# A change to a kernel

A Trainium2 kernel in Tile. Each change is traced through the code before it is run; then its result is given, and at the end why.

## The reference

~~~python
import jax, jax.numpy as jnp
from jax import lax
import numpy as np
D_MODEL = 2048
BATCH = 1
SEQ = 256
DEPTH = 1
CHUNK = 64
GLA_HEADS = 4
GLA_V = D_MODEL // 2
GLA_DV = GLA_V // GLA_HEADS
GLA_DK = GLA_DV // 2
GLA_QK = GLA_HEADS * GLA_DK
GLA_LOWRANK = 16
GLA_TAU = 16.0
CONV_WIDTH = D_MODEL // 2
CONV_K = 3
D_FF = 11 * D_MODEL // 4
EPS = 1e-6
SPLITS = (GLA_QK, GLA_QK, GLA_V, GLA_V, GLA_LOWRANK,
          CONV_WIDTH, CONV_WIDTH, CONV_WIDTH, D_MODEL, D_MODEL)
N_IN = sum(SPLITS)
kernel_name = "hybrid_gla_shortconv_convffn_adaln"
def rmsnorm(x, g):
    xf = x.astype(jnp.float32)
    y = xf * lax.rsqrt(jnp.mean(xf * xf, axis=-1, keepdims=True) + EPS)
    return (y * g.astype(jnp.float32)).astype(x.dtype)
def causal_dwconv(x, w):
    k = w.shape[0]
    s = x.shape[1]
    xp = jnp.pad(x, ((0, 0), (k - 1, 0), (0, 0)))
    y = w[0] * xp[:, 0:s]
    for i in range(1, k):
        y = y + w[i] * xp[:, i:i + s]
    return y
def gla_chunked(q, k, v, log_a):
    b, s, h, dk = q.shape
    dv = v.shape[-1]
    nc = s // CHUNK
    def to_chunks(t):
        return t.reshape(b, nc, CHUNK, h, t.shape[-1]).transpose(1, 0, 3, 2, 4)
    def step(state, inp):
        q_c, k_c, v_c, a_c = inp
        cum = jnp.cumsum(a_c, axis=2)
        cum_end = cum[:, :, -1:, :]
        k_dec = k_c * jnp.exp(cum_end - cum)
        state = (jnp.exp(cum_end[:, :, 0, :])[..., None] * state
                 + jnp.einsum('bhld,bhle->bhde', k_dec, v_c))
        o_c = jnp.einsum('bhld,bhde->bhle', q_c, state)
        return state, o_c
    s0 = jnp.zeros((b, h, dk, dv), jnp.float32)
    _, o = lax.scan(step, s0, (to_chunks(q), to_chunks(k), to_chunks(v), to_chunks(log_a)))
    return o.transpose(1, 0, 3, 2, 4).reshape(b, s, h, dv)
def token_mixer(h, w_in, w_a2, b_a2, gla_norm_g, w_out_gla, conv_mix_w, w_out_conv, w_o):
    bsz, s, _ = h.shape
    split_idx = [int(i) for i in np.cumsum(SPLITS)[:-1]]
    q, k, v, r, lr, cb, cc, cx, ga, gb = jnp.split(h @ w_in, split_idx, axis=-1)
    log_a = jax.nn.log_sigmoid((lr @ w_a2 + b_a2).astype(jnp.float32)) / GLA_TAU
    heads = lambda t, d: t.astype(jnp.float32).reshape(bsz, s, GLA_HEADS, d)
    o = gla_chunked(heads(q, GLA_DK) * (GLA_DK ** -0.5), heads(k, GLA_DK),
                    heads(v, GLA_DV), heads(log_a, GLA_DK))
    o = rmsnorm(o, gla_norm_g).astype(h.dtype).reshape(bsz, s, GLA_V)
    y_a = (o * jax.nn.silu(r)) @ w_out_gla
    y_b = (cb * causal_dwconv(cc * cx, conv_mix_w)) @ w_out_conv
    m = jax.nn.sigmoid(ga) * y_a + jax.nn.sigmoid(gb) * y_b
    return m @ w_o
def channel_mixer(h, w_up, ffn_conv_w, w_down):
    gate, up = jnp.split(h @ w_up, 2, axis=-1)
    return (jax.nn.gelu(causal_dwconv(gate, ffn_conv_w)) * up) @ w_down
def setup_inputs(seed: int = 0) -> dict:
    key = jax.random.key(seed)
    ks = jax.random.split(key, 16)
    nrm = lambda k, shape, scale: jax.random.normal(k, shape, jnp.float32) * scale
    return {
        "x": nrm(ks[0], (BATCH, SEQ, D_MODEL), 1.0),
        "c": nrm(ks[1], (BATCH, D_MODEL), 1.0),
        "w_ada": nrm(ks[2], (DEPTH, D_MODEL, 6 * D_MODEL), 0.5 * D_MODEL ** -0.5),
        "b_ada": nrm(ks[3], (DEPTH, 6 * D_MODEL), 0.01),
        "norm_g": 1.0 + nrm(ks[4], (DEPTH, 4, D_MODEL), 0.05),
        "w_in": nrm(ks[5], (DEPTH, D_MODEL, N_IN), D_MODEL ** -0.5),
        "w_a2": nrm(ks[6], (DEPTH, GLA_LOWRANK, GLA_QK), GLA_LOWRANK ** -0.5),
        "b_a2": nrm(ks[7], (DEPTH, GLA_QK), 0.1),
        "gla_norm_g": 1.0 + nrm(ks[8], (DEPTH, GLA_DV), 0.05),
        "w_out_gla": nrm(ks[9], (DEPTH, GLA_V, D_MODEL), GLA_V ** -0.5),
        "conv_mix_w": nrm(ks[10], (DEPTH, CONV_K, CONV_WIDTH), 0.5),
        "w_out_conv": nrm(ks[11], (DEPTH, CONV_WIDTH, D_MODEL), CONV_WIDTH ** -0.5),
        "w_o": nrm(ks[12], (DEPTH, D_MODEL, D_MODEL), D_MODEL ** -0.5),
        "w_up": nrm(ks[13], (DEPTH, D_MODEL, 2 * D_FF), D_MODEL ** -0.5),
        "ffn_conv_w": nrm(ks[14], (DEPTH, CONV_K, D_FF), 0.5),
        "w_down": nrm(ks[15], (DEPTH, D_FF, D_MODEL), D_FF ** -0.5),
    }
def reference(x, c, w_ada, b_ada, norm_g, w_in, w_a2, b_a2, gla_norm_g, w_out_gla,
              conv_mix_w, w_out_conv, w_o, w_up, ffn_conv_w, w_down):
    for l in range(DEPTH):
        mod = jax.nn.silu(c) @ w_ada[l] + b_ada[l]
        sh1, sc1, g1, sh2, sc2, g2 = [t[:, None, :] for t in jnp.split(mod, 6, axis=-1)]
        h = rmsnorm(x, norm_g[l, 0]) * (1.0 + sc1) + sh1
        y = token_mixer(h, w_in[l], w_a2[l], b_a2[l], gla_norm_g[l], w_out_gla[l],
                        conv_mix_w[l], w_out_conv[l], w_o[l])
        x = x + g1 * rmsnorm(y, norm_g[l, 1])
        h = rmsnorm(x, norm_g[l, 2]) * (1.0 + sc2) + sh2
        y = channel_mixer(h, w_up[l], ffn_conv_w[l], w_down[l])
        x = x + g2 * rmsnorm(y, norm_g[l, 3])
    return x
_drawn_inputs = setup_inputs
def setup_inputs(seed=0):
    import zlib
    import numpy as np
    out = dict(_drawn_inputs(seed))
    spreads = {}
    factors = {'b_ada': 3.39, 'b_a2': 7.13, 'gla_norm_g': 7.474}
    for name, (base, spread) in spreads.items():
        noise = np.random.default_rng([zlib.crc32(name.encode()), seed]).standard_normal(out[name].shape)
        drawn = base * np.exp(spread * noise) if base else spread * noise
        out[name] = __import__('jax').numpy.asarray(drawn.astype(out[name].dtype))
    for name, factor in factors.items():
        out[name] = (out[name] * factor).astype(out[name].dtype)
    return out
~~~

## The kernel

This version passes the check below. Parts that the changes do not touch are left out, as marked.

~~~python
from contextlib import ExitStack
import concourse.bass as bass
import concourse.tile as tile
from concourse import mybir
from concourse.masks import make_identity, make_lower_triangular
from concourse._compat import with_exitstack
F32 = mybir.dt.float32
F32R = mybir.dt.float32r
AF = mybir.ActivationFunctionType
ALU = mybir.AluOpType
AX = mybir.AxisListType
PSUM = bass.MemoryType.PSUM
P = 128
T = 256
D = 2048
KD = D // P
H = 4
DK = 128
DV = 256
LR = 16
CW = 1024
# ... lines 22 to 24 left out
TAU = 16.0
KT = 2
NC = 512
# ... lines 28 to 49 stand in the diff
        return pool.tile(list(shape), dt, tag=tag, bufs=bufs, name=f"{tag}_{count[0]}")
    def mm_banks():
        count[0] += 1
        return psum.tile([P, 2, 512], F32, tag="mm", bufs=3, name=f"mm_{count[0]}")
    def sm_bank():
        count[0] += 1
        return psum.tile([P, 512], F32, tag="sm", bufs=2, name=f"sm_{count[0]}")
    def t2(cols=512):
        return sb([P, cols], "t2", 4)
    def t1(cols=T):
        return sb([P, cols], "t1", T1)
    def f(ap):
        return ap.bitcast(F32)
    ident = sb([P, P], "ident")
# ... lines 64 to 66 left out
    eps = sb([P, 1], "eps")
# ... lines 68 to 71 left out
    sel = sb([P, 32], "sel")
    nc.vector.reduce_sum(sel, ident.rearrange("p (q m) -> p m q", q=4), axis=AX.X)
    sel2 = sb([P, 2, 32], "sel2")
# ... lines 75 to 106 stand in the diff
        r = sb([P, 2], "rs2", 2)
        nc.scalar.activation(r, src, AF.Sqrt, scale=1.0 / n, bias=eps)
        nc.vector.reciprocal(r, r)
        ps = sm_bank()
        for s in range(2):
            dg = t1(P)
# ... lines 113 to 139 stand in the diff
    bmod1 = sb([P, 2, KD], "bmod1")
    nc.vector.tensor_copy(bmod1[:, 0, :], b_col[:, 0:16])
    nc.vector.tensor_scalar_add(bmod1[:, 1, :], b_col[:, 16:32], 1.0)
    acc_s, cols_s = {}, {}
    folded = []
    def fold(acc):
        n = acc.shape[-1]
        tr = sb([P, CW], "raw", RAW_BUFS)[:, 0:n]
        nc.vector.transpose(tr, acc)
        part = sb([P, 32], "fold", 4)[:, 0:n // 32]
# ... lines 150 to 155 left out
    def sum_cols(s, lhs, rhs):
        a, b = SLICES[s]
        n = b - a
        first = s not in cols_s
        if first:
            cols_s[s] = sm_bank()
        for j in range(2):
            for q in range(n):
                nc.tensor.matmul(cols_s[s][:, n * j + q:n * j + q + 1], lhs[:, j, q * P:(q + 1) * P], rhs,
                                 start=first and j == 0 and q == 0, stop=False, skip_group_check=True)
    def make_h(s):
        with tc.high_priority():
            make_h_(s)
    def make_h_(s):
        a, b = SLICES[s]
        n = b - a
        first = s not in cols_s
        ps = sm_bank() if first else cols_s.pop(s)
# ... lines 174 to 177 left out
        for k in range(a, b):
            scale, bias = mod1[:, 1, k:k + 1], mod1[:, 0, k:k + 1]
# ... lines 180 to 189 left out
    class Chunk:
        def __init__(self, group, k0):
            self.g, self.k0 = group, k0
        def dma(self):
            g = self.g
            self.raw = sb([P, KT, NC], "raw", RAW_BUFS)
            r = g.row0 + self.k0 * P
            nc.sync.dma_start(
                self.raw, g.w[r:r + KT * P, g.n0:g.n0 + NC].rearrange("(t p) n -> p t n", p=P))
        def split(self):
            self.hi = sb([P, KT, NC], "whi", SPLIT_BUFS, F32R)
# ... lines 201 to 224 stand in the diff
                first_in_bank = first and (j % 2 == 0 or not self.pair)
# ... lines 226 to 282 stand in the diff
            self.state = None
        def dma(self):
            self.raw = sb([P, CW], "raw", RAW_BUFS)
            nc.sync.dma_start(self.raw, w_ada[0, self.k * P:(self.k + 1) * P, self.c0:self.c0 + CW])
        def split(self):
            if self.k == 0:
                gemv_acc[self.c0] = sb([P, CW], "acc", 1)
                nc.vector.tensor_scalar_mul(gemv_acc[self.c0], self.raw, sil[:, 0:1])
            else:
                a = gemv_acc[self.c0]
                nc.vector.scalar_tensor_tensor(
# ... lines 294 to 337 stand in the diff
            ch = stream[i]
# ... lines 339 to 354 stand in the diff
            pos[2] += 1
            if each and isinstance(ch, Chunk):
                each()
    hh = lambda k, n: h_hi[:, k, 0:n]
    hl = lambda k, n: h_lo[:, k, 0:n]
# ... lines 360 to 370 stand in the diff
            nc.scalar.mul(dst[:, a, :], pt[:, a, 0:T], w(0, a))
            for i in (1, 2):
                nc.vector.scalar_tensor_tensor(dst[:, a, :], pt[:, a, i:T + i], w(i, a), dst[:, a, :],
                                               op0=ALU.mult, op1=ALU.add)
# ... lines 375 to 378 left out
    def post_cx(g):
        def post(j, v):
            pt = padded()
            nc.vector.tensor_mul(pt[:, :, 2:], v, cc_t[g][:, 0, j:j + 2, :])
            conv(cc_t[g][:, 1, j:j + 2, :], pt, lambda i, a: cw(i, 4 * g + j + a))
        return post
    def split_pair(hi, lo, src):
        copy = nc.scalar.copy(hi, src)
        nc.vector.tensor_sub(lo, src, f(hi))
        return copy.ins
    def tiles(t, n=2):
        return t.rearrange("p (a t) -> p a t", a=n)
    def post_cb(g):
        def post(j, v):
            if not yb:
                yb["t"] = sb([P, 2, 8, T], "B", 1, F32R)
            t = tiles(t2())
            nc.vector.tensor_mul(t, v, cc_t[g][:, 1, j:j + 2, :])
# ... lines 397 to 442 stand in the diff
            while not done(g):
                yield
            d = t[:, 4 * g:4 * g + 4, :]
            nc.scalar.activation(d, d, AF.Sigmoid)
            yield
    def silus(t):
        for j in range(4):
            d = t[:, 2 * j:2 * j + 2, :]
            g = tiles(t2())
            nc.scalar.activation(g, d, AF.Sigmoid)
            nc.vector.tensor_mul(d, d, g)
            yield
    def post_ga(g):
        def post(j, v):
            if not ga_t:
                ga_t["t"] = sb([P, KD, T], "B")
            nc.scalar.copy(ga_t["t"][:, 4 * g + j:4 * g + j + 4, :], v)
            ga_t["done"] = g + 1
        return post
    dtot = sb([P, 16], "dtot")
    def gla_gates():
        w_lr_raw = sb([P, KD, LR], "t1", T1)
        w_a2b = sb([2 * LR + 1, 512], "t2", 4)
# ... lines 466 to 470 left out
        w2 = sb([P, KD, 2 * LR], "t2", 4, F32R)
# ... lines 472 to 474 left out
        ps = sm_bank()
        for k in range(KD):
            nc.tensor.matmul(ps[0:2 * LR, 0:T], w2[:, k, :], hh(k, T), start=k == 0, stop=False, skip_group_check=True)
            nc.tensor.matmul(ps[0:LR, 0:T], w2[:, k, 0:LR], hl(k, T), start=False, stop=k == KD - 1,
                             skip_group_check=True)
            if k % 4 == 3:
                yield
        lrT = sb([2 * LR + 1, T], "t1", T1)
# ... lines 483 to 513 left out
        ps = sm_bank()
        for s in range(2):
            for i in range(2):
                c4 = 2 * s + i
                for r in range(4):
                    nc.tensor.matmul(ps[32 * r:32 * r + 32, 4 * c4:4 * c4 + 4], sel2[:, i, :], parts_[s][:, r, :],
# ... lines 520 to 529 stand in the diff
            kv = [sm_bank(), sm_bank()]
            for c4 in range(4):
                s, half = c4 // 2, c4 % 2
                rows = slice(64 * half, 64 * half + 64)
                nc.tensor.matmul(kv[half][:, s * DV:(s + 1) * DV], kd[rows, s, h * DK:(h + 1) * DK],
                                 v[rows, s, h * DV:(h + 1) * DV], start=True, stop=True)
# ... lines 536 to 559 left out
            rs = t1()
            nc.scalar.activation(rs, pm[:, 0:T], AF.Sqrt, scale=1.0 / DV, bias=eps)
            nc.vector.reciprocal(rs, rs)
            yield
            o = t2()
# ... lines 565 to 571 stand in the diff
    m_t, y_t = {}, {}
    gg1 = sb([P, KD], "gg1")
    def post_ya(g):
        def post(j, v):
            if not m_t:
                m_t["hi"] = sb([P, KD, T + 2], "H1", 1, F32R)
                m_t["lo"] = sb([P, KD, T], "H2", 1, F32R)
            k = 4 * g + j
            t = tiles(t2())
            nc.vector.tensor_mul(t, v, ga_t["t"][:, k:k + 2, :])
            nc.vector.tensor_add(t, t, gb_t["t"][:, k:k + 2, :])
            split_pair(m_t["hi"][:, k:k + 2, 0:T], m_t["lo"][:, k:k + 2, :], t)
        return post
    ys = sb([P, 2, 4], "ys")
    r1 = sb([P, 2], "r1")
    rows = {}
    def to_rows(name, cols, tag, bufs, after):
        ps = sm_bank()
        nc.tensor.transpose(ps[0:KD, 0:P], cols, ident)
# ... lines 591 to 605 stand in the diff
            nc.scalar.activation(t2(), ps, AF.Square, accum_out=ys[:, s, i:i + 1])
        def post(ps):
            if not y_t:
                y_t["t"] = sb([P, 2, D], "A")
            for s in range(2):
                squares(s, ps[:, s, :])
            g = rows["g1"][:, n].rearrange("p (o n) -> p o n", o=1).to_broadcast([P, 2, 512])
            nc.vector.tensor_mul(y_t["t"][:, :, n], ps, g)
# ... lines 614 to 624 left out
    def cols_of(dst, add, mul, mod, half):
        def done(acc):
            part = fold(acc)
            hooks.setdefault(pos[1] + LAG, []).append(lambda: cols(part))
        def cols(part):
# ... lines 630 to 641 left out
    gemvs = []
    for mod, dst, add, mul in ((2, gg1, None, ng(1)), (4, s2, 1.0, ng(2)), (3, sh2, None, None)):
# ... lines 644 to 650 left out
    def merge(chunks, extra, every):
        got, n = [], 0.0
        for ch in chunks:
            got.append(ch)
            n += 1.0 / every
            while n >= 1.0 and extra:
# ... lines 657 to 688 stand in the diff
    ogh = lambda k, n: og["hi"][:, k, 0:n]
    ogl = lambda k, n: og["lo"][:, k, 0:n]
    for i in range(4):
        late += Feat(w_out_gla[0], 512 * i, 8, ogh, ogl, post_ya(i), per=2).chunks()
    mh = lambda k, n: m_t["hi"][:, k, 0:n]
    ml = lambda k, n: m_t["lo"][:, k, 0:n]
    for i in range(4):
# ... lines 696 to 704 stand in the diff
    xl = lambda k, n: xs["lo"][:, k, 0:n]
    r2 = {}
    act = {}
    gl = {}
    def normed(ps):
        b = sb([P, 2], "bias", 4)
# ... lines 711 to 714 left out
    def post_gate(g):
        def post(j, ps):
            if j == 0:
                gl[g] = sb([P, 4, T], "c4", 2)
            t, b = normed(ps)
            pt = padded()
            for a in range(2):
                nc.scalar.activation(pt[:, a, 2:], t[:, a, :], AF.Identity, bias=b[:, a:a + 1])
            cv = tiles(t2())
            conv(cv, pt, lambda i, a: fw(i, 4 * g + j + a))
            nc.scalar.activation(gl[g][:, j:j + 2, :], cv, AF.Gelu_apprx_tanh)
        return post
# ... lines 727 to 733 stand in the diff
                                               op0=ALU.add, op1=ALU.mult)
            split_pair(act[g][:, 0, j:j + 2, :], act[g][:, 1, j:j + 2, :], t)
        return post
    yp = {}
# ... lines 738 to 748 stand in the diff
            d = yp["t"][:, :, n]
            if part == 0:
                nc.scalar.copy(d, ps)
            else:
# ... lines 753 to 763 stand in the diff
    def finish(s):
# ... lines 765 to 776 stand in the diff
        for g in range(a, b):
            ffn += Feat(w_up[0], 512 * g, KD, xh, xl, post_gate(g), pair=False, cols=T + 2).chunks()
            ffn += Feat(w_up[0], FF + 512 * g, KD, xh, xl, post_up(g), pair=False, cols=T + 2).chunks()
        ah = lambda k, n, a=a: act[a + k // 4][:, 0, k % 4, 0:n]
# ... lines 781 to 787 stand in the diff
    bg = None
    def later_loads():
        v_3 = t2(2 * P)
# ... lines 791 to 794 left out
        for a in range(2):
            ps = sm_bank()
            nc.tensor.transpose(ps[:, 0:66], v_3[0:66, a * P:(a + 1) * P], ident[0:66, 0:66])
            nc.vector.tensor_copy(f_col[:, 66 * a:66 * (a + 1)], ps[:, 0:66])
# ... lines 799 to 807 stand in the diff
    def gla_then_gates():
        yield from gla_heads()
        yield from sigmoids(ga_t["t"], lambda g: ga_t["done"] > g)
# ... lines 811 to 817 stand in the diff
    pump(n_mixer - 4 - pos[2])
    warm(AF.Sqrt)
    pump(4)
    ssq2 = sb([P, 2, 4], "ssq2")
    with tc.high_priority():
        xs["hi"] = sb([P, KD, T + 2], "H1", 1, F32R)
        xs["lo"] = sb([P, KD, T], "H2", 1, F32R)
        nc.vector.tensor_copy(xs["hi"][:, :, T], sh2)
        nc.vector.tensor_sub(xs["hi"][:, :, T + 1], sh2, f(xs["hi"][:, :, T]))
# ... lines 827 to 840 stand in the diff
                    nc.scalar.mul(hi, x1, sc)
                    nc.vector.scalar_tensor_tensor(xs["lo"][:, k + a, :], x1, sc, f(hi),
                                                   op0=ALU.mult, op1=ALU.subtract)
# ... lines 844 to 850 stand in the diff
        nc.vector.reduce_sum(ssqr, ssq2, axis=AX.X)
        yield
        with tc.high_priority():
            r2["t"] = sb([P, T], "rms", 1)
            nc.scalar.copy(r2["t"], rstd(ssqr, D))
    bg = norm2()
    pump(1)
    pump(6, each=step_bg)
    run_all(bg)
    bg = None
    pump(stream.index(g2_at) + 4 - pos[2])
    bg = to_rows("g2", gg2, "B", 1, og["last"])
# ... lines 863 to 869 stand in the diff
    import numpy as _np
    import concourse.bacc as _bacc
    from concourse.bass_utils import run_bass_kernel_spmd as _run
    nc = _bacc.Bacc("TRN2", target_bir_lowering=False, num_devices=1)
    arrays, args = {}, []
    for name in _INS:
        a = _np.ascontiguousarray(inputs[name])
        arrays[f"in_{name}_dram"] = a
        args.append(nc.dram_tensor(f"in_{name}_dram", a.shape, mybir.dt.from_np(a.dtype), kind="ExternalInput").ap())
    args.append(nc.dram_tensor("out_dram", (1, T, D), F32, kind="ExternalOutput").ap())
# ... lines 880 to 883 left out
~~~

## The check

Each version is built for the chip and then run in the instruction-level simulator with its race detector on. The run must end, and the outputs must be finite and agree with the reference within bounds. A version can fail by a data race, a semaphore race, a deadlock, NaN or inf, wrong values, a read of memory that it has not written, or a refusal by the build. The simulator fills memory that was never written with NaN and refuses most reads of bytes that still belong to an earlier tile. Tile gives a tile its slot at its first write; tiles of one tag take their slots in the order in which the code first writes them, while other ready work may be reordered; a deadlock over slots is found when the kernel is built.

## Change 1, to the kernel above

~~~diff
--- before.py
+++ after.py
@@ -28,22 +28,25 @@
 C_Q, C_K, C_V, C_R, C_LR = 0, 512, 1024, 2048, 3072
 C_CB, C_CC, C_CX = 3088, 4112, 5136
 C_GA, C_GB = 6160, 8208
-RAW_BUFS, SPLIT_BUFS = 5, 4
-LOOK_SPLIT, LOOK_DMA = 4, 8
+RAW_BUFS, SPLIT_BUFS, LOOK_SPLIT, LOOK_DMA = 6, 4, 4, 10
 T1 = 4
-LEAD = 4
+G8 = 4
+SHARE_N = [14, 32, 32, 16]
+SHARE = [10, 30, 24, 12]
 LAG = 4
 HOLD = 3
-KEEP = 1
-SLICES = [(0, 4), (4, 8), (8, 12), (12, 16)]
-BURST, SPARE, AFTER, DELAY = 0, 3, 1, 2
-ON_PE = {(0, k) for k in (9, 11, 13)}
+KEEP = 0
+SLICES = [(0, 2), (2, 6), (6, 10), (10, 14), (14, 16)]
+SPARE, AFTER, DELAY = [4, 5, 5, 6], 6, 5
+PRE = 2
+ON_PE = {(0, i) for i in ()}
 @with_exitstack
 def hybrid_layer(ctx, tc, x, c, w_ada, b_ada, norm_g, w_in, w_a2, b_a2, gla_norm_g,
                  w_out_gla, conv_mix_w, w_out_conv, w_o, w_up, ffn_conv_w, w_down, out):
     nc = tc.nc
     pool = ctx.enter_context(tc.tile_pool(name="sb", bufs=1))
     psum = ctx.enter_context(tc.tile_pool(name="ps", bufs=1, space=PSUM))
+    dram = ctx.enter_context(tc.tile_pool(name="dram", bufs=1, space=bass.MemoryType.DRAM))
     count = [0]
     def sb(shape, tag, bufs=1, dt=F32):
         count[0] += 1
@@ -75,32 +78,32 @@
     nc.gpsimd.memset(sel2, 0.0)
     for i in range(2):
         nc.vector.tensor_copy(sel2[64 * i:64 * i + 64, i, :], sel[64 * i:64 * i + 64, :])
-    x_tok = sb([P, 2, D], "XF")
+    xin = {"t": sb([P, 2, D], "XF")}
     v_c = t2(P)
     nc.sync.dma_start(v_c[0:16, :], c.rearrange("b (r p) -> (b r) p", p=P))
     for s in range(2):
-        nc.sync.dma_start(x_tok[:, s, :], x[0, s * P:(s + 1) * P, :])
+        nc.sync.dma_start(xin["t"][:, s, :], x[0, s * P:(s + 1) * P, :])
     v_1 = t2(P)
-    nc.scalar.dma_start(v_1[0:96, :], b_ada.rearrange("l (r p) -> (l r) p", p=P))
+    nc.sync.dma_start(v_1[0:96, :], b_ada.rearrange("l (r p) -> (l r) p", p=P))
     v_2 = t2(P)
-    nc.scalar.dma_start(v_2[0:64, :], norm_g.rearrange("l n (r p) -> (l n r) p", p=P))
-    nc.scalar.dma_start(v_2[64:88, :], conv_mix_w.rearrange("l k (r p) -> (l k r) p", p=P))
-    nc.scalar.dma_start(v_2[88:90, :], gla_norm_g.rearrange("l (r p) -> (l r) p", p=P))
+    nc.sync.dma_start(v_2[0:64, :], norm_g.rearrange("l n (r p) -> (l n r) p", p=P))
+    nc.sync.dma_start(v_2[64:88, :], conv_mix_w.rearrange("l k (r p) -> (l k r) p", p=P))
+    nc.sync.dma_start(v_2[88:90, :], gla_norm_g.rearrange("l (r p) -> (l r) p", p=P))
     def to_cols(src, rows, tag):
         ps = sm_bank()
         nc.tensor.transpose(ps[:, 0:rows], src, ident[0:rows, 0:rows])
         t = sb([P, rows], tag)
         nc.vector.tensor_copy(t, ps[:, 0:rows])
         return t
+    def warm(func, src=eps):
+        nc.scalar.activation(sb([P, 1], "warm", 2), src, func)
+    warm(AF.Sigmoid)
     c_col = to_cols(v_c[0:16, :], 16, "ccol")
     sil = sb([P, KD], "sil")
-    nc.scalar.activation(sil, c_col, AF.Sigmoid)
+    sig = nc.scalar.activation(sil, c_col, AF.Sigmoid)
     nc.vector.tensor_mul(sil, sil, c_col)
-    b_col = to_cols(v_1[0:96, :], 96, "bcol")
-    p_col = to_cols(v_2[0:90, :], 90, "pcol")
-    ng = lambda i: p_col[:, 16 * i:16 * (i + 1)]
-    cw = lambda k, j: p_col[:, 64 + 8 * k + j:64 + 8 * k + j + 1]
-    gln = lambda i: p_col[:, 88 + i:89 + i]
+    with tc.issue_after(sig.ins):
+        warm(AF.Sqrt)
     f_col = sb([P, 132], "fcol")
     fw = lambda k, j: f_col[:, NFF * k + j:NFF * k + j + 1]
     def rstd(src, n):
@@ -113,27 +116,33 @@
             nc.vector.tensor_scalar_mul(dg, ident, r[:, s:s + 1])
             nc.tensor.matmul(ps[:, s * P:(s + 1) * P], ones, dg, start=True, stop=True)
         return ps[:, 0:T]
-    def warm(func):
-        nc.scalar.activation(sb([P, 1], "warm", 2), eps, func)
     def over(row, n):
         return row.rearrange("p (o t) -> p o t", o=1).to_broadcast([P, n, T])
     ssq = sb([P, 2], "ssq")
     for s in range(2):
-        junk = sb([P, D], "g8", 5)
-        nc.scalar.activation(junk, x_tok[:, s, :], AF.Square, accum_out=ssq[:, s:s + 1])
+        junk = sb([P, D], "g8", G8)
+        with tc.issue_after(sig.ins):
+            nc.scalar.activation(junk, xin["t"][:, s, :], AF.Square, accum_out=ssq[:, s:s + 1])
     r0 = sb([P, 2], "r0")
+    nc.scalar.activation(r0, ssq, AF.Sqrt, scale=1.0 / D, bias=eps)
+    nc.vector.reciprocal(r0, r0)
     xn = sb([P, KD, T], "B")
+    dg = []
     for s in range(2):
-        r = r0[:, s:s + 1]
-        nc.scalar.activation(r, ssq[:, s:s + 1], AF.Sqrt, scale=1.0 / D, bias=eps)
-        nc.vector.reciprocal(r, r)
-        xt = sb([P, D], "g8", 5)
-        nc.vector.tensor_scalar_mul(xt, x_tok[:, s, :], r)
-        for q in range(4):
-            ps = sm_bank()
-            for a in range(4):
-                nc.tensor.transpose(ps[:, a * P:(a + 1) * P], xt[:, (4 * q + a) * P:(4 * q + a + 1) * P], ident)
-            nc.scalar.copy(xn[:, 4 * q:4 * q + 4, s * P:(s + 1) * P], ps.rearrange("p (a t) -> p a t", a=4))
+        dg.append(t1(P))
+        nc.vector.tensor_scalar_mul(dg[s], ident, r0[:, s:s + 1])
+    for q in range(8):
+        ps = sm_bank()
+        for a in range(2):
+            for s in range(2):
+                nc.tensor.matmul(ps[:, a * T + s * P:a * T + (s + 1) * P],
+                                 xin["t"][:, s, (2 * q + a) * P:(2 * q + a + 1) * P], dg[s], start=True, stop=True)
+        nc.scalar.copy(xn[:, 2 * q:2 * q + 2, :], ps.rearrange("p (a t) -> p a t", a=2))
+    b_col = to_cols(v_1[0:96, :], 96, "bcol")
+    p_col = to_cols(v_2[0:90, :], 90, "pcol")
+    ng = lambda i: p_col[:, 16 * i:16 * (i + 1)]
+    cw = lambda k, j: p_col[:, 64 + 8 * k + j:64 + 8 * k + j + 1]
+    gln = lambda i: p_col[:, 88 + i:89 + i]
     h_hi = sb([P, KD, T + 2], "H1", 1, F32R)
     h_lo = sb([P, KD, T], "H2", 1, F32R)
     mod1 = sb([P, 2, KD], "mod1")
@@ -201,24 +210,30 @@
             nc.scalar.copy(self.hi, self.raw)
             self.lo = sb([P, KT, NC], "wlo", SPLIT_BUFS, F32R)
             nc.vector.tensor_sub(self.lo, self.raw, f(self.hi))
+        def prep(self):
+            self.g.prep(self)
         def mm(self):
             self.g.mm(self)
     class Feat:
-        def __init__(self, w, n0, kts, hi, lo, post, row0=0, pair=True, cols=T, segs=None, per=4, apart=False):
+        def __init__(self, w, n0, kts, hi, lo, post, row0=0, pair=True, cols=T, per=4, acc=None):
             self.w, self.n0, self.kts, self.hi, self.lo = w, n0, kts, hi, lo
             self.post, self.row0, self.pair, self.cols = post, row0, pair, cols
-            self.segs, self.per, self.apart = segs or [(0, kts)], per, apart
+            self.per, self.acc = per, acc
+            self.segs = SLICES if acc else [(0, kts)]
         def chunks(self):
             return [Chunk(self, k) for k in range(0, self.kts, KT)]
+        def view(self):
+            return self.ps[0].rearrange("p b (a t) -> p (b a) t", a=2)
+        def prep(self, ch):
+            if ch.k0 in [a for a, _ in self.segs]:
+                self.ps = [mm_banks() for _ in range(1 if self.pair else 2)]
+                if ch.k0:
+                    nc.scalar.copy(self.view(), self.acc())
         def mm(self, ch):
-            seg = [i for i, (a, b) in enumerate(self.segs) if a <= ch.k0 < b][0]
-            first, last = ch.k0 == self.segs[seg][0], ch.k0 + KT == self.segs[seg][1]
-            if first:
-                self.ps = [mm_banks() for _ in range(1 if self.pair and not self.apart else 2)]
+            first = ch.k0 == 0
+            last = ch.k0 + KT == self.kts
             for j in range(4):
-                if self.apart:
-                    dst = self.ps[j // 2][:, 0, (j % 2) * T:(j % 2 + 1) * T]
-                elif self.pair:
+                if self.pair:
                     dst = self.ps[0][:, j // 2, (j % 2) * T:(j % 2 + 1) * T]
                 else:
                     dst = self.ps[j // 2][:, j % 2, 0:self.cols]
@@ -226,57 +241,60 @@
                 for t in range(KT):
                     k = ch.k0 + t
                     n = slice(j * P, (j + 1) * P)
-                    end = last and t == KT - 1
+                    end = ch.k0 + KT in [b for _, b in self.segs] and t == KT - 1
                     for i, (w, m, cols) in enumerate((
                         (ch.hi, self.hi, self.cols), (ch.hi, self.lo, T), (ch.lo, self.hi, self.cols))):
                         nc.tensor.matmul(
                             dst[:, 0:cols], w[:, t, n], m(k, cols),
                             start=first_in_bank and t == 0 and i == 0, stop=end and i == 2,
                             skip_group_check=True)
-                if last and (not self.pair or self.apart) and j % 2:
-                    ps = self.ps[j // 2]
-                    self.post(j - 1, tiles(ps[:, 0, :]) if self.apart else ps)
-            if last and self.pair and not self.apart:
-                v = self.ps[0].rearrange("p b (a t) -> p (b a) t", a=2)
+                if last and not self.pair and j % 2:
+                    self.post(j - 1, self.ps[j // 2])
+            if last and self.pair:
                 for j in range(0, 4, self.per):
-                    if len(self.segs) > 1:
-                        self.post(j, v[:, j:j + self.per, :], seg)
-                    else:
-                        self.post(j, v[:, j:j + self.per, :])
+                    self.post(j, self.view()[:, j:j + self.per, :])
+            elif not last and ch.k0 + KT in [b for _, b in self.segs]:
+                nc.scalar.copy(self.acc(), self.view())
     class Tok:
-        def __init__(self, w, n0, kts, hi, lo, post, row0=0, segs=None, tail=False):
+        def __init__(self, w, n0, kts, hi, lo, post, row0=0, acc=None, tail=False, pre=None):
+            self.pre = pre
             self.w, self.n0, self.kts, self.hi, self.lo = w, n0, kts, hi, lo
-            self.post, self.row0, self.tail = post, row0, tail
-            self.segs = segs or [(0, kts)]
+            self.post, self.row0, self.tail, self.acc = post, row0, tail, acc
+            self.segs = SLICES if acc else [(0, kts)]
             self.held = []
         def chunks(self):
             return [Chunk(self, k) for k in range(0, self.kts, KT)]
-        def mm(self, ch):
-            seg = [i for i, (a, b) in enumerate(self.segs) if a <= ch.k0 < b][0]
-            first, last = ch.k0 == self.segs[seg][0], ch.k0 + KT == self.segs[seg][1]
-            if first:
+        def prep(self, ch):
+            if ch.k0 in [a for a, _ in self.segs]:
                 self.ps = mm_banks()
                 self.out = [mm_banks()[:, 0, :] if self.tail and s else self.ps[:, s, :] for s in range(2)]
-            self.held.append((ch, first, last))
+                if ch.k0:
+                    nc.scalar.copy(self.ps, self.acc())
+                elif self.pre:
+                    for s in range(2):
+                        nc.scalar.copy(self.out[s], self.pre()[:, s, :])
+        def mm(self, ch):
+            first, last = ch.k0 == 0 and not self.pre, ch.k0 + KT == self.kts
+            end = ch.k0 + KT in [b for _, b in self.segs]
+            self.held.append((ch, first, end))
             if self.tail and self.kts - HOLD * KT <= ch.k0 and not last:
                 return
             for s in range(2):
-                for c, first, last in self.held:
+                for c, first, end in self.held:
                     for t in range(KT):
                         k = c.k0 + t
                         for i, (m, w) in enumerate(((self.hi, c.hi), (self.hi, c.lo), (self.lo, c.hi))):
                             nc.tensor.matmul(
                                 self.out[s], m(k, T)[:, s * P:(s + 1) * P], w[:, t, :],
                                 start=first and t == 0 and i == 0,
-                                stop=last and t == KT - 1 and i == 2)
+                                stop=end and t == KT - 1 and i == 2, skip_group_check=True)
                 if last and self.tail:
                     self.post(s, self.out[s])
             self.held = []
             if last and not self.tail:
-                if len(self.segs) > 1:
-                    self.post(self.ps, seg)
-                else:
-                    self.post(self.ps)
+                self.post(self.ps)
+            elif end and not last:
+                nc.scalar.copy(self.acc(), self.ps)
     class Gemv:
         def __init__(self, mod, half, k, done):
             self.c0, self.k, self.done = mod * D + half * CW, k, done
@@ -294,44 +312,58 @@
                     a, self.raw, sil[:, self.k:self.k + 1], a, op0=ALU.mult, op1=ALU.add)
             if self.k == KD - 1:
                 self.done(gemv_acc.pop(self.c0))
+        def prep(self):
+            pass
         def mm(self):
             pass
     class Ada:
-        def __init__(self, s, k):
-            self.s, self.k = s, k
+        def __init__(self, s, i):
+            self.s, self.i = s, i
             a, b = SLICES[s]
             self.c0, self.n = a * P, (b - a) * P
+            self.nk = CW // (2 * self.n)
+            self.k0 = i * self.nk
+            self.last = self.k0 + self.nk == KD
         def dma(self):
-            self.raw = sb([P, 2, self.n], "raw", RAW_BUFS)
+            self.raw = sb([P, 2, self.nk, self.n], "raw", RAW_BUFS)
             for j in range(2):
-                nc.sync.dma_start(self.raw[:, j, :], w_ada[0, self.k * P:(self.k + 1) * P,
-                                                           j * D + self.c0:j * D + self.c0 + self.n])
+                c0 = j * D + self.c0
+                nc.sync.dma_start(self.raw[:, j], w_ada[0, self.k0 * P:(self.k0 + self.nk) * P, c0:c0 + self.n]
+                                  .rearrange("(t p) n -> p t n", p=P))
         def split(self):
-            s, k = self.s, self.k
-            if (s, k) not in ON_PE:
-                sc = sil[:, k:k + 1]
+            s = self.s
+            for t in range(self.nk):
+                if (s, self.i) in ON_PE:
+                    break
+                raw, sc = self.raw[:, :, t, :], sil[:, self.k0 + t:self.k0 + t + 1]
                 if s not in acc_s:
                     acc_s[s] = sb([P, 2, self.n], "c4", 2)
-                    nc.vector.tensor_scalar_mul(acc_s[s], self.raw, sc)
+                    nc.vector.tensor_scalar_mul(acc_s[s], raw, sc)
                 else:
                     a = acc_s[s]
-                    nc.vector.scalar_tensor_tensor(a, self.raw, sc, a, op0=ALU.mult, op1=ALU.add)
-            if k == KD - 1:
+                    nc.vector.scalar_tensor_tensor(a, raw, sc, a, op0=ALU.mult, op1=ALU.add)
+            if self.last:
                 with tc.high_priority():
                     acc_s[s] = fold(acc_s[s].rearrange("p j n -> p (j n)"))
+        def prep(self):
+            pass
         def mm(self):
             s = self.s
-            if (s, self.k) in ON_PE:
-                sum_cols(s, self.raw, sil[:, self.k:self.k + 1])
-            if self.k == KD - 1:
-                hooks.setdefault(pos[2] + (DELAY if s else 0), []).append(lambda: make_h(s))
+            if (s, self.i) in ON_PE:
+                for t in range(self.nk):
+                    sum_cols(s, self.raw[:, :, t, :], sil[:, self.k0 + t:self.k0 + t + 1])
+            if self.last:
+                hooks.setdefault(min(pos[2] + (DELAY if s else 0), starts[s] - 1), []).append(lambda: make_h(s))
+    def adas(s):
+        a, b = SLICES[s]
+        return [Ada(s, i) for i in range(2 * (b - a) * KD * P // CW)]
     def run_all(g):
         for _ in g:
             pass
     gemv_acc = {}
     stream = []
     hooks = {}
-    pos = [0, 0, 0]
+    pos = [0, 0, 0, 0]
     def pump(n_mm, look_dma=LOOK_DMA, each=None):
         for _ in range(n_mm):
             i = pos[2]
@@ -339,16 +371,19 @@
             while pos[0] < min(len(stream), i + 1 + look_dma) and pos[0] < pos[1] + RAW_BUFS:
                 stream[pos[0]].dma()
                 pos[0] += 1
-            while pos[1] < min(len(stream), i + 1 + LOOK_SPLIT, KD + 1 if i < KD else len(stream)):
+            while pos[1] < min(len(stream), i + 1 + LOOK_SPLIT, first_w + 1 if i < first_w else len(stream)):
                 if pos[1] >= pos[0]:
                     stream[pos[0]].dma()
                     pos[0] += 1
-                if KD <= pos[1] < KD + AFTER:
-                    with tc.issue_after(folded[min(pos[1] - KD, 1)]):
+                if first_w <= pos[1] < first_w + AFTER:
+                    with tc.issue_after(folded[min(pos[1] - first_w, 1)]):
                         stream[pos[1]].split()
                 else:
                     stream[pos[1]].split()
                 pos[1] += 1
+            while pos[3] < min(len(stream), i + 1 + PRE):
+                stream[pos[3]].prep()
+                pos[3] += 1
             stream[i].mm()
             for g in hooks.pop(i, ()):
                 g()
@@ -360,11 +395,52 @@
     win = w_in[0]
     cc_t = {}
     yb = {}
-    def post_cc(g):
-        def post(j, v, seg):
-            if seg == 0:
-                cc_t[g] = sb([P, 2, 4, T], "g8", 5)
-            gather(cc_t[g][:, 0], v, seg)
+    gb_t, ga_t = {}, {}
+    qk, vt, sr, og = {}, {}, {}, {}
+    def acc_cc(g):
+        def acc():
+            if g not in cc_t:
+                cc_t[g] = sb([P, 2, 4, T], "g8", G8)
+            return cc_t[g][:, 0]
+        return acc
+    def acc_cx(g):
+        def acc():
+            if not sr:
+                sr["t"] = sb([P, 2, 8, T], "XF")
+            return sr["t"][:, 1, 4 * g:4 * g + 4, :]
+        return acc
+    def acc_r(g):
+        def acc():
+            if not sr:
+                sr["t"] = sb([P, 2, 8, T], "XF")
+            return sr["t"][:, 0, 4 * g:4 * g + 4, :]
+        return acc
+    def acc_gb(g):
+        def acc():
+            if not gb_t:
+                gb_t["t"] = sb([P, KD, T], "A")
+            return gb_t["t"][:, 4 * g:4 * g + 4, :]
+        return acc
+    def acc_q():
+        if not qk:
+            qk["t"] = sb([P, 2, 1024], "g8", G8)
+        return tiles(qk["t"][:, 0], 4)
+    def acc_k():
+        if not qk:
+            qk["t"] = sb([P, 2, 1024], "g8", G8)
+        return qk["t"][:, 1].rearrange("p (s n) -> p s n", s=2)
+    def acc_v(g):
+        def acc():
+            if not vt:
+                vt["t"] = sb([P, 2, CW], "g8", G8)
+            return vt["t"][:, :, g * 512:(g + 1) * 512]
+        return acc
+    def keep(acc, scale=None):
+        def post(*args):
+            if scale is None:
+                nc.scalar.copy(acc(), args[-1])
+            else:
+                nc.scalar.mul(acc(), args[-1], scale)
         return post
     def conv(dst, pt, w):
         for a in range(2):
@@ -397,46 +473,10 @@
             k = 4 * g + j
             split_pair(yb["t"][:, 0, k:k + 2, :], yb["t"][:, 1, k:k + 2, :], t)
         return post
-    gb_t, ga_t = {}, {}
-    def gather(d, ps, seg, scale=None):
-        if seg == 0:
-            if scale is None:
-                nc.scalar.copy(d, ps)
-            else:
-                nc.scalar.mul(d, ps, scale)
-        elif scale is None:
-            nc.vector.tensor_add(d, ps, d)
-        else:
-            nc.vector.scalar_tensor_tensor(d, ps, scale, d, op0=ALU.mult, op1=ALU.add)
-    def post_gb(g):
-        def post(j, v, seg=0):
-            if not gb_t:
-                gb_t["t"] = sb([P, KD, T], "A")
-            gather(gb_t["t"][:, 4 * g + j:4 * g + j + 4, :], v, seg)
-        return post
     def post_yb(g):
         def post(j, v):
             u = gb_t["t"][:, 4 * g + j:4 * g + j + 4, :]
             nc.vector.tensor_mul(u, v, u)
-        return post
-    qk, vt, sr, og = {}, {}, {}, {}
-    def post_q(j, v, seg):
-        if not qk:
-            qk["t"] = sb([P, 2, 1024], "g8", 5)
-        gather(tiles(qk["t"][:, 0], 4), v, seg, DK ** -0.5)
-    def post_k(ps, seg):
-        gather(qk["t"][:, 1].rearrange("p (s n) -> p s n", s=2), ps, seg)
-    def post_v(g):
-        def post(ps, seg):
-            if not vt:
-                vt["t"] = sb([P, 2, CW], "g8", 5)
-            gather(vt["t"][:, :, g * 512:(g + 1) * 512], ps, seg)
-        return post
-    def post_r(g):
-        def post(j, v):
-            if not sr:
-                sr["t"] = sb([P, 8, T], "g8", 5)
-            nc.scalar.copy(sr["t"][:, 4 * g + j:4 * g + j + 4, :], v)
         return post
     def sigmoids(t, done=lambda g: True):
         for g in range(4):
@@ -520,10 +560,10 @@
                                      start=True, stop=True, skip_group_check=True)
         nc.scalar.activation(dtot, ps[:, 0:16], AF.Exp, scale=1.0 / TAU)
     def gla_heads():
-        yield from silus(sr["t"])
+        yield from silus(sr["t"][:, 0])
         kd = qk["t"][:, 1].rearrange("p (s d) -> p s d", s=2)
-        og["hi"] = sb([P, 8, T], "g8", 5, F32R)
-        og["lo"] = sb([P, 8, T], "g8", 5, F32R)
+        og["hi"] = sb([P, 8, T], "g8", G8, F32R)
+        og["lo"] = sb([P, 8, T], "g8", G8, F32R)
         v = vt["t"]
         for h in range(H):
             S = sb([P, 4, DV], "c4", 2)
@@ -565,7 +605,7 @@
             ov = o.rearrange("p (a t) -> p a t", a=2)
             nc.vector.tensor_mul(ov, po.rearrange("p (a t) -> p a t", a=2), over(rs, 2))
             for dv in range(2):
-                nc.vector.scalar_tensor_tensor(ov[:, dv, :], ov[:, dv, :], gln(dv), sr["t"][:, 2 * h + dv, :],
+                nc.vector.scalar_tensor_tensor(ov[:, dv, :], ov[:, dv, :], gln(dv), sr["t"][:, 0, 2 * h + dv, :],
                                                op0=ALU.mult, op1=ALU.mult)
             og["last"] = split_pair(og["hi"][:, 2 * h:2 * h + 2, :], og["lo"][:, 2 * h:2 * h + 2, :], ov)
             yield
@@ -591,15 +631,11 @@
         by = t1(P)
         nc.vector.tensor_copy(by[0:KD, :], ps[0:KD, 0:P])
         yield
+        there = dram.tile([KD, P], F32, name="row_" + name)
+        nc.gpsimd.dma_start(there, by[0:KD, :])
         rows[name] = sb([P, D], tag, bufs)
-        for q in range(4):
-            ps = sm_bank()
-            for j in range(4):
-                nc.tensor.matmul(ps[:, j * P:(j + 1) * P], ident[0:KD, 4 * q + j:4 * q + j + 1].to_broadcast([KD, P]),
-                                 by[0:KD, :], start=True, stop=True)
-            with tc.issue_after(after):
-                nc.scalar.copy(rows[name][:, 512 * q:512 * (q + 1)], ps)
-            yield
+        with tc.issue_after(after):
+            nc.gpsimd.dma_start(rows[name], there.rearrange("(o k) p -> o (k p)", o=1).to_broadcast([P, D]))
     def post_y(i):
         n = slice(512 * i, 512 * (i + 1))
         def squares(s, ps):
@@ -657,32 +693,39 @@
                 got.append(extra.pop(0))
                 n -= 1.0
         return got
-    early = [Feat(win, C_GB + 512 * i, KD, hh, hl, post_gb(i), segs=SLICES if i >= KEEP else None) for i in range(4)]
-    early += [Feat(win, C_Q, KD, hh, hl, post_q, segs=SLICES), Tok(win, C_K, KD, hh, hl, post_k, segs=SLICES)]
-    early += [Tok(win, C_V + 512 * i, KD, hh, hl, post_v(i), segs=SLICES) for i in range(2)]
-    early += [Feat(win, C_CC + 512 * i, KD, hh, hl, post_cc(i), segs=SLICES) for i in range(2)]
+    def feat(c0, acc, post=None, per=4):
+        return Feat(win, c0, KD, hh, hl, post or keep(acc), acc=acc, per=per)
+    def tok(c0, acc):
+        return Tok(win, c0, KD, hh, hl, keep(acc), acc=acc)
+    early = [feat(C_GB + 512 * i, acc_gb(i)) for i in range(4)]
+    for i in range(KEEP):
+        early[i].segs = [(0, KD)]
+    early += [feat(C_Q, acc_q, keep(acc_q, DK ** -0.5)), tok(C_K, acc_k)]
+    early += [tok(C_V + 512 * i, acc_v(i)) for i in range(2)]
+    early += [feat(C_CC + 512 * i, acc_cc(i)) for i in range(2)]
+    early += [feat(C_CX + 512 * i, acc_cx(i), post_cx(i), 2) for i in range(2)]
+    early += [feat(C_R + 512 * i, acc_r(i)) for i in range(2)]
     ech = [g.chunks() for g in early]
-    stream += [Ada(0, k) for k in range(KD)]
+    starts = []
+    stream += adas(0)
+    first_w = len(stream)
     for s, (a, b) in enumerate(SLICES):
         part = [ch for g in ech for ch in g if a <= ch.k0 < b]
+        starts.append(len(stream))
         if s + 1 == len(SLICES):
             last_slice = part
             break
-        nxt = [Ada(s + 1, k) for k in range(KD)]
-        stream += part[:2] + nxt[:BURST]
-        nxt = nxt[BURST:]
-        stream += merge(part[2:], nxt, (len(part) - 2 - SPARE) / (KD - BURST))
+        nxt = adas(s + 1)
+        stream += part[:2] + merge(part[2:], nxt, (len(part) - 2 - SPARE[s]) / len(nxt))
         assert not nxt
     late = []
-    for g in (Feat(win, C_CX, KD, hh, hl, post_cx(0), per=2), Feat(win, C_CB, KD, hh, hl, post_cb(0), per=2),
-              Feat(win, C_CX + 512, KD, hh, hl, post_cx(1), per=2), Feat(win, C_CB + 512, KD, hh, hl, post_cb(1), per=2),
-              Feat(win, C_R, KD, hh, hl, post_r(0)), Feat(win, C_R + 512, KD, hh, hl, post_r(1))):
-        late += g.chunks()
-    gla_at = late[-1]
+    for i in range(2):
+        late += Feat(win, C_CB + 512 * i, KD, hh, hl, post_cb(i), per=2).chunks()
     ybh = lambda k, n: yb["t"][:, 0, k, 0:n]
     ybl = lambda k, n: yb["t"][:, 1, k, 0:n]
     for i in range(4):
         late += Feat(w_out_conv[0], 512 * i, 8, ybh, ybl, post_yb(i)).chunks()
+    gla_at = late[-1]
     for i in range(4):
         late += Feat(win, C_GA + 512 * i, KD, hh, hl, post_ga(i)).chunks()
     gla_to = late[-1]
@@ -696,9 +739,11 @@
         late += Tok(w_o[0], 512 * i, KD, mh, ml, post_y(i), tail=i == 3).chunks()
     early_to = last_slice[-1]
     late = last_slice + late
-    late = late[:LEAD] + merge(late[LEAD:], gemvs, (len(late) - LEAD - 8) / len(gemvs))
+    for n, e in zip(SHARE_N, SHARE):
+        stream += merge(late[:n], gemvs[:e], (n - .5) / max(e, 1))
+        late, gemvs = late[n:], gemvs[e:]
+    stream += merge(late[:-8], gemvs, (len(late) - 8) / max(len(gemvs), 1)) + late[-8:]
     assert not gemvs
-    stream += late
     n_mixer = len(stream)
     xs = {}
     xh = lambda k, n: xs["hi"][:, k, 0:n]
@@ -727,7 +772,7 @@
     def post_up(g):
         def post(j, ps):
             if j == 0:
-                act[g] = sb([P, 2, 4, T], "g8", 5, F32R)
+                act[g] = sb([P, 2, 4, T], "g8", G8, F32R)
             t, b = normed(ps)
             for a in range(2):
                 nc.vector.scalar_tensor_tensor(t[:, a, :], t[:, a, :], b[:, a:a + 1], gl[g][:, j + a, :],
@@ -738,11 +783,9 @@
     zs = sb([P, 8], "zs")
     def post_down(part, i):
         n = slice(512 * i, 512 * (i + 1))
-        def sums(s):
-            d = yp["t"][:, s, n]
-            j = t2()
-            nc.scalar.activation(j, d, AF.Square, accum_out=zs[:, 4 * s + i:4 * s + i + 1])
-            nc.vector.tensor_mul(d, d, rows["g2"][:, n])
+        def sums(s, ps):
+            nc.scalar.activation(t2(), ps, AF.Square, accum_out=zs[:, 4 * s + i:4 * s + i + 1])
+            nc.vector.tensor_mul(yp["t"][:, s, n], ps, rows["g2"][:, n])
         def post(ps):
             if not yp:
                 yp["t"] = sb([P, 2, D], "A")
@@ -753,11 +796,9 @@
                 nc.vector.tensor_add(d, ps, d)
             if part == 2:
                 for s in range(2):
-                    sums(s)
+                    sums(s, d[:, s, :])
         def post_last(s, ps):
-            d = yp["t"][:, s, n]
-            nc.vector.tensor_add(d, ps, d)
-            sums(s)
+            sums(s, ps)
             finish(s)
         return post_last if part == 2 and i == 3 else post
     z = sb([P, 2], "zr")
@@ -765,12 +806,14 @@
         nc.vector.reduce_sum(z[:, s:s + 1], zs[:, 4 * s:4 * s + 4], axis=AX.X)
         nc.scalar.activation(z[:, s:s + 1], z[:, s:s + 1], AF.Sqrt, scale=1.0 / D, bias=eps)
         nc.vector.reciprocal(z[:, s:s + 1], z[:, s:s + 1])
-        o = sb([P, D], "g8", 5)
+        o = sb([P, D], "g8", G8)
         for i in range(4):
             n = slice(512 * i, 512 * (i + 1))
-            nc.vector.scalar_tensor_tensor(o[:, n], yp["t"][:, s, n], z[:, s:s + 1], x_tok[:, s, n],
+            nc.vector.scalar_tensor_tensor(o[:, n], yp["t"][:, s, n], z[:, s:s + 1], xin["t"][:, s, n],
                                            op0=ALU.mult, op1=ALU.add)
             (nc.sync if i % 2 else nc.scalar).dma_start(out[0, s * P:(s + 1) * P, n], o[:, n])
+    def so_far():
+        return yp["t"][:, :, 3 * 512:]
     ffn = []
     parts = ((0, 4), (4, 8), (8, 11))
     for part, (a, b) in enumerate(parts):
@@ -781,7 +824,7 @@
         al = lambda k, n, a=a: act[a + k // 4][:, 1, k % 4, 0:n]
         for i in range(4):
             ffn += Tok(w_down[0], 512 * i, 4 * (b - a), ah, al, post_down(part, i), row0=a * 512,
-                       tail=part == 2 and i == 3).chunks()
+                       tail=part == 2 and i == 3, pre=so_far if part == 2 and i == 3 else None).chunks()
     g2_at = gemvs2[-1]
     stream += ffn[:16] + merge(ffn[16:], gemvs2, 6)
     assert not gemvs2
@@ -799,9 +842,9 @@
     def step_bg():
         if bg is not None:
             next(bg, None)
-    pump(stream.index(early_to) + 1 - 16)
+    pump(stream.index(early_to) + 1 - 14)
     later_loads()
-    pump(16)
+    pump(14)
     bg = gla_gates()
     pump(stream.index(gla_at) + 1 - pos[2], each=step_bg)
     run_all(bg)
@@ -811,7 +854,10 @@
     bg = gla_then_gates()
     pump(stream.index(gla_to) + 1 - pos[2], each=step_bg)
     run_all(bg)
-    bg = to_rows("g1", gg1, "g8", 5, og["last"])
+    xin["t"] = sb([P, 2, D], "XF")
+    for s in range(2):
+        nc.sync.dma_start(xin["t"][:, s, :], x[0, s * P:(s + 1) * P, :])
+    bg = to_rows("g1", gg1, "g8", G8, og["last"])
     pump(6, each=step_bg)
     run_all(bg)
     bg = None
@@ -827,14 +873,14 @@
         for q in range(4):
             n = slice(512 * q, 512 * (q + 1))
             for s in range(2):
-                nc.vector.scalar_tensor_tensor(x_tok[:, s, n], y_t["t"][:, s, n], r1[:, s:s + 1], x_tok[:, s, n],
+                nc.vector.scalar_tensor_tensor(xin["t"][:, s, n], y_t["t"][:, s, n], r1[:, s:s + 1], xin["t"][:, s, n],
                                                op0=ALU.mult, op1=ALU.add)
             for k in range(4 * q, 4 * q + 4, 2):
                 ps = sm_bank()
                 for a in range(2):
                     for s in range(2):
                         nc.tensor.transpose(ps[:, a * T + s * P:a * T + (s + 1) * P],
-                                            x_tok[:, s, (k + a) * P:(k + a + 1) * P], ident)
+                                            xin["t"][:, s, (k + a) * P:(k + a + 1) * P], ident)
                 for a in range(2):
                     sc, x1 = s2[:, k + a:k + a + 1], ps[:, a * T:(a + 1) * T]
                     hi = xs["hi"][:, k + a, 0:T]
@@ -844,7 +890,7 @@
     def norm2():
         for q in range(4):
             for s in range(2):
-                nc.scalar.activation(t2(), x_tok[:, s, 512 * q:512 * (q + 1)], AF.Square,
+                nc.scalar.activation(t2(), xin["t"][:, s, 512 * q:512 * (q + 1)], AF.Square,
                                      accum_out=ssq2[:, s, q:q + 1])
             yield
         ssqr = sb([P, 2], "ssqr")
@@ -863,7 +909,9 @@
     pump(6, each=step_bg)
     run_all(bg)
     bg = None
-    pump(len(stream) - pos[2])
+    pump(len(stream) - pos[2] - 6)
+    warm(AF.Sqrt, zs[:, 6:7])
+    pump(6)
 _INS = ["x", "c", "w_ada", "b_ada", "norm_g", "w_in", "w_a2", "b_a2", "gla_norm_g", "w_out_gla",
         "conv_mix_w", "w_out_conv", "w_o", "w_up", "ffn_conv_w", "w_down"]
 def kernel(**inputs):
~~~

### Trace

1. The diff, in order.
 - Constants: RAW_BUFS goes 5 to 6, g8 goes 5 to 4 slots, five SLICES, PRE = 2, ON_PE empty, and a DRAM pool.
 - Preamble: `x_tok` becomes `xin["t"]` (tag XF), loads move to the sync queue, and `xn` comes from matmuls against diagonals `dg` (t1).
 - Feat/Tok: `prep` copies an SBUF partial into PSUM (tag mm, 3 slots of two banks), and matmuls after slice 0 run with start=False.
 - Ada takes `nk` k-tiles per chunk, with new hook positions; `pump` gains `pos[3]`.
 - The acc_* closures put partials in g8, A and XF; `sr` moves to XF.
 - `to_rows` goes through DRAM; stream merging uses SHARE.
 - The last down group is seeded from `so_far`; x is reloaded; a final `warm` is added.

2. Preamble. `r0` is [P,2], from `ssq` columns that both Squares write. `dg[s]` is diag(r). The matmul takes x [128 tokens, 128 features] as stationary, so out = x.T @ diag(r), which is the scaled transpose. Four start=True matmuls fill the columns of one sm bank; the Trainium skill's PSUM page says start clears bits and not data, so the four blocks survive. `b_col` and `p_col` are now made later; their first printed use, `bmod1`, comes after that. `v_c`, `v_1` and `v_2` hold three of four t2 slots.

3. Ada. Slice (0,2): n = 256, nk = 1024/512 = 2, chunks 2·2·16·128/1024 = 8. Slice (2,6): n = 512, nk = 1, 16 chunks. The raw tile is always 1024 elements. The last chunk of slice 0 has k0 = 14, 14 + 2 = 16 = KD. The hook key is min(pos+5, starts[s]-1); the last Ada sits below starts[s], so the key is never already past, and `make_h(s)` precedes that slice's first mm. The middle of `make_h_` and the tail of `fold` are left out; `n` is their parameter.

4. Could `folded[min(..., 1)]` be short with AFTER = 6? The lines that fill it are left out; index 1 already stood in the expression. Nothing printed shows a failure.

5. Merge counts. Slice 0: (14-2-4)/16 = 0.5, two Adas per chunk, all 16 gone after 8. Slice 1: (28-2-5)/16 = 1.3125 over 26 chunks, enough. Gemvs number 96 and SHARE takes 76, leaving 20 over 24 chunks at every = 1.2. Could rounding lose the last one and trip the assert? 1/1.2 rounds above 5/6; six additions with ties to even end at about 1 + 4e-16, so the residue is nonnegative and all 20 go. The late split 14/32/32/16 matches last slice, cb plus w_out_conv, ga, and w_out_gla.

6. The riskiest place: `nc.scalar.copy(self.view(), self.acc())` and then start=False. The skill's PSUM page says an engine write leaves the written bits alone, and a later matmul adds only where the bit is set. Who sets the bits in each mm slot? In slice 0, 14 one-chunk groups cycle over three slots. A Feat starts at j = 0 and j = 2, one per bank; j = 1 and j = 3 find clear bits, overwrite and set them. After the group all 512 columns of both banks on 128 partitions are set. Tok covers 512 columns per bank too. From slice 1 on there is no start, so the bits stay set and the seed is added to.

7. Last down group: `pre=so_far`, also without start. Before it, up/gate groups write only `0:self.cols` = 258 columns per bank after a start, leaving 254 bits clear. Does a seeded tile land in such a slot? After the last up group come down 0, 1 and 2 of part 2, each one mm tile with start and 512 columns in both banks. In rotation they cover all three slots; down 3 then takes the two first covered, with down 2 in the third. Its out[1] is bank 0 of a second tile, also fully set. Only a slot choice out of rotation would break this; the printed lines show none.

8. Seed contents. `so_far` is yp[:, :, 1536:], the sum of parts 0 and 1, written many chunks earlier. `post_last` squares and multiplies `ps`, the whole sum, and then writes yp. For q the scale is applied only in the final `keep`, and partials stay unscaled. Shapes: `view()` [P,4,256] against acc_q [P,4,256]; `self.ps` [P,2,512] against acc_k and acc_v [P,2,512].

9. Slot deadlock on mm with PRE = 2? At chunk i tiles of i, i+1 and i+2 may exist: three one-slot groups. The copy for i+2 waits for i-1, whose mm and closing copy are already issued. At down 3, two tiles are seeded while down 2 holds one: three in all. Unseeded FFN pairs take slots only at mm. Closed.

10. g8 with four slots. Slice 0 first writes qk, vt, cc0 and cc1. og hi/lo come after gla_at, the last w_out_conv chunk, when `post_cb` has read both cc tiles. rows g1 follows qk and vt. act needs four per part, and a part's downs precede the next part's ups. `finish(0)` takes its o beside acts 8, 9 and 10, of which 9 and 10 are still read for s = 1: the fourth slot serves.

11. XF. `sr` takes the slot after the xn matmuls; [P,2,8,256] is 16 KiB, as is x. `post_cx` in the last slice reads cc_t[g][:,0], completed by the earlier cc groups. The new `xin["t"]` is made after `run_all(bg)`, when the silus and all heads are traced. The sync DMA waits for them; none of them needs a later load.

12. raw. Six outstanding plus fold's `tr`: the oldest is released by its own split, traced before `tr`. Space: +4 KiB raw, -8 KiB g8.

13. `to_rows`: `there` [16,128] is written and read by gpsimd DMAs on one Tile DRAM tile, so Tile orders them by semaphore. The row view [1,2048] broadcasts a source, which may repeat. Here `issue_after` binds only instructions on the scalar engine, that of `og["last"]`. Rows are read in post_y and sums after `run_all`.

14. `warm(AF.Sqrt, zs[:, 6:7])`: column 6 is s = 1, i = 2, and `pump(len - 6)` stops after down 2's post, the last group being six chunks. It is written.

15. Weighing. The riskiest new access is the seeded start=False accumulation; full-width start groups in each mm slot close it, with some remaining doubt over slot choice before down 3 and over the left-out lines. No printed line gives a certain fault. The forecast is a pass; failing that, wrong values.

Verdict before the run: it passes the check (chance of passing: 77 in 100).

### Result

The version passed the check.

## Why change 1 passed

A near version gave wrong values:

~~~text
output 0 (1, 256, 2048): relative error 1.510e-01 (under 2e-2 is asked for); farthest at (0, 3, 1457): 2.817751407623291 for 0.0029687881469726562
~~~

From that version to this one:

~~~diff
--- before.py
+++ after.py
@@ -271,6 +271,4 @@
                 if ch.k0:
                     nc.scalar.copy(self.ps, self.acc())
-                elif self.pre and not self.tail:
-                    nc.scalar.copy(self.ps, self.pre())
                 elif self.pre:
                     for s in range(2):
@@ -792,9 +790,12 @@
             if not yp:
                 yp["t"] = sb([P, 2, D], "A")
-            if part < 2:
-                nc.scalar.copy(yp["t"][:, :, n], ps)
+            d = yp["t"][:, :, n]
+            if part == 0:
+                nc.scalar.copy(d, ps)
             else:
+                nc.vector.tensor_add(d, ps, d)
+            if part == 2:
                 for s in range(2):
-                    sums(s, ps[:, s, :])
+                    sums(s, d[:, s, :])
         def post_last(s, ps):
             sums(s, ps)
@@ -812,6 +813,6 @@
                                            op0=ALU.mult, op1=ALU.add)
             (nc.sync if i % 2 else nc.scalar).dma_start(out[0, s * P:(s + 1) * P, n], o[:, n])
-    def so_far(i):
-        return lambda: yp["t"][:, :, 512 * i:512 * (i + 1)]
+    def so_far():
+        return yp["t"][:, :, 3 * 512:]
     ffn = []
     parts = ((0, 4), (4, 8), (8, 11))
@@ -824,5 +825,5 @@
         for i in range(4):
             ffn += Tok(w_down[0], 512 * i, 4 * (b - a), ah, al, post_down(part, i), row0=a * 512,
-                       tail=part == 2 and i == 3, pre=so_far(i) if part else None).chunks()
+                       tail=part == 2 and i == 3, pre=so_far if part == 2 and i == 3 else None).chunks()
     g2_at = gemvs2[-1]
     stream += ffn[:16] + merge(ffn[16:], gemvs2, 6)
~~~

The riskiest access is the seeded accumulation: `nc.scalar.copy` writes a partial sum into PSUM, then matmuls add to it with `start=False`. The rule is from the Trainium skill's page on PSUM: engine writes leave the `has_written` bits alone; a matmul without start adds where the bit is set and overwrites where it is clear; start clears the whole bank's bits on the 32-partition quadrants that its matmul writes.

Gate and up groups start a bank but write only `dst[:, 0:cols]`, 258 of 512 columns, so 254 columns are left clear. The near version's `pre=so_far(i) if part else None` sent seeded groups straight into such slots, and their seed was lost from bank column 258 on. Its message fits: 1457 - 1024 = 433, beyond 258. Output column 1457 lies in 1024 to 1535, which down group 2 writes; the message does not say whether part 1 or part 2 lost its seed.

The passing line is `pre=so_far if part == 2 and i == 3 else None`. Down groups 0 to 2 of part 2 start with full 512-column matmuls in both banks, setting every bit before the seeded group; `nc.vector.tensor_add(d, ps, d)` adds the earlier parts in SBUF. In the mixer, the slice 0 groups set all bits too: a Tok with 512-column matmuls, a Feat with two 256-column halves per bank. That each slot is covered rests on slot rotation; the passing run agrees with it.

On a chip. No chip run of this version is shown, and a pass in the simulator leaves that open.

The trace in hindsight. Step 7 decided it: start on 258 columns leaves 254 bits clear, and three full-width groups precede the seeded one; step 6 gives the same reason for the mixer. One slip: step 10 says "act needs four per part", but `(8, 11)` needs three, as that step's own "acts 8, 9 and 10" shows. Step 5's "Gemvs number 96" and step 4's `folded` rest on left-out lines. The result settles, for the simulator, the doubt over slot choice before down 3, the left-out tails of `fold` and `make_h_`, and the merge assert. The trace found no second fault.

To carry over. Where a change seeds PSUM with an engine copy and accumulates without start, check which columns, on which 32-partition quadrants, the slot's previous matmul groups wrote since their last start or 1- or 2-byte transpose: every column with a seed other than 0 needs its bit set on each quadrant it covers.
